# A change to a kernel

A Trainium2 kernel in Tile. Each change is traced through the code before it is run; then its result is given, and at the end why.

## The inputs

From the reference program:

~~~python
D_MODEL = 1024
BATCH = 1
SEQ = 512
DEPTH = 1
BRANCH_WIDTH = D_MODEL
N_BRANCH = 3
EPS = 1e-6
NEG_INF = -1e30
FORCED = 1e4
LRU_WIDTH = BRANCH_WIDTH
LRU_BLOCKS = 8
LRU_BLOCK = LRU_WIDTH // LRU_BLOCKS
CONV_WIDTH = 4
LRU_C = 8.0
NSA_HEADS = 16
NSA_KV_HEADS = 4
NSA_GROUP = NSA_HEADS // NSA_KV_HEADS
NSA_HEAD_DIM = BRANCH_WIDTH // NSA_HEADS
NSA_WIDTH = NSA_HEADS * NSA_HEAD_DIM
CMP_BLOCK = 32
CMP_STRIDE = 16
CMP_HIDDEN = 256
SLC_BLOCK = 64
SLC_TOP_N = 8
SLC_Q_BLOCK = 64
WINDOW = 256
Q_BLOCK = 128
GLA_HEADS = 4
GLA_KEY_WIDTH = D_MODEL // 2
GLA_VALUE_WIDTH = BRANCH_WIDTH
GLA_DK = GLA_KEY_WIDTH // GLA_HEADS
GLA_DV = GLA_VALUE_WIDTH // GLA_HEADS
GLA_GATE_RANK = 16
GLA_TAU = 16.0
GLA_CHUNK = 32
REL_BUCKETS = 32
REL_MAX_EXACT = 16
REL_MAX_DIST = 128
D_FF = -(-8 * D_MODEL // (3 * 256)) * 256
IN_WIDTH = sum(IN_SIZES)
DEPTH_2 = 2
N_MIXERS = 2
SSD_D_INNER = 2 * D_MODEL
SSD_HEAD_DIM = 64
SSD_N_HEADS = SSD_D_INNER // SSD_HEAD_DIM
SSD_N_GROUPS = 4
def setup_inputs(seed=0):
    out = dict(first_inputs(seed))
    for name, value in second_inputs(seed + 1).items():
        if name != "x":
            out[name + "_2"] = value
    return out
def setup_inputs(seed=0):
    import zlib
    import numpy as np
    out = dict(_drawn_inputs(seed))
    spreads = {}
    factors = {'lru_b_gates': 8.0,
     'ssd_conv_b_2': 8.0,
     'ssd_d_2': 8.0,
     'ssd_norm_w_2': 8.0,
     'moe_b_router_group_2': 8.0,
     'moe_b_router_expert_2': 7.078}
    for name, (base, spread) in spreads.items():
        noise = np.random.default_rng([zlib.crc32(name.encode()), seed]).standard_normal(out[name].shape)
        drawn = base * np.exp(spread * noise) if base else spread * noise
        out[name] = jnp.asarray(drawn.astype(out[name].dtype))
    for name, factor in factors.items():
        out[name] = (out[name] * factor).astype(out[name].dtype)
    return out
~~~

## The kernel

This version passes the check below. Parts that the changes do not touch are left out, as marked.

~~~python
import math
from contextlib import ExitStack
import numpy as np
import concourse.bass as bass
import concourse.tile as tile
from concourse import mybir
F = mybir.dt.float32
R = mybir.dt.float32r
BF = mybir.dt.bfloat16
I32 = mybir.dt.int32
U32 = mybir.dt.uint32
AF = mybir.ActivationFunctionType
# ... lines 13 to 17 left out
D = 1024
# ... lines 19 to 38 left out
    for _ in range(n):
# ... lines 40 to 43 left out
        self.t, self.at = t, 0
    def tile(self, shape, dtype, **kw):
        n = int(np.prod(shape[1:]))
        v = self.t[:shape[0], self.at:self.at + n]
        self.at += n
        return v if len(shape) == 2 else v.rearrange("p (a b) -> p a b", b=shape[-1])
class Cols:
    def __init__(self):
        self.parts, self.at, self.n = [], {}, 0
# ... lines 53 to 56 left out
        self.at[name] = (self.n, a.shape[1])
# ... lines 58 to 101 left out
class Slot:
    def __init__(self, base, i):
        pair = lambda name, n, at: [base.in_slot(f"{k}{name}_{i}", i, [128, n], d, 4 * at) for k, d in (("raw", F), ("lo", R))]
# ... lines 105 to 112 left out
class Base:
    SLOTS = 7
    def __init__(self, ctx, tc, a, out):
# ... lines 116 to 118 left out
        self.ps = self.pool(ctx, "ps", space=PSUM)
# ... lines 120 to 124 left out
        self.ident = self.cc("ident")
# ... lines 126 to 131 left out
        nc.alloc_sbuf_tensor("slots", [128, (self.SLOTS + 4) * 2048], F)
        self.slots = [Slot(self, i) for i in range(self.SLOTS)]
        self.order, self.at = range(5), 0
# ... lines 135 to 143 left out
    def pool(self, st, name, bufs=1, **kw):
# ... lines 145 to 149 left out
    def mm(self, name="mm", tag=None):
        tag = tag or next(iter(self.ptags))
        return self.pm.tile([128, 512], F, name=name, tag=tag, bufs=self.ptags[tag])
    def acc(self, name="acc"):
        return self.ps.tile([128, 512], F, name=name, tag="acc", bufs=2)
    def tp(self, name="tp"):
        return self.ps.tile([128, 512], F, name=name, tag="tp", bufs=2)
# ... lines 157 to 160 left out
    def split(self, raw, hi, lo):
        nc = self.nc
        nc.scalar.activation(hi, raw, AF.Copy)
        nc.vector.tensor_tensor(lo, raw, hi, op=OP.subtract)
    def in_slot(self, name, i, shape, dtype, at=0):
        return self.nc.alloc_sbuf_tensor_at(name, shape, dtype, offset=self.slot0 + 8192 * i + at).ap()
    def stage_in(self, name):
        return [self.in_slot(f"{name}{i}", self.SLOTS + 2 * i, [128, 8, 512], R) for i in range(2)]
# ... lines 169 to 171 left out
    def piece(self, segs, r0, kn):
        nc = self.nc
        hi = self.wsp.tile([128, 4, 512], R, name="whi")
        rows = []
        for j, half in enumerate(self.wslot().half):
# ... lines 177 to 186 left out
            nc.scalar.activation(h, t[:, :, :o], AF.Copy)
# ... lines 188 to 190 left out
    def g_fm(self, segs, x, evac, K=8):
        nc = self.nc
        width = sum(n for _, _, n in segs)
        nt = -(-width // 128)
        ps = [None] * nt
        for kc in range(0, K, 4):
            kn = min(4, K - kc)
            hi, lo = self.piece(segs, kc * 128, kn)
            for j in range(nt):
                m = min(128, width - 128 * j)
                if kc == 0:
                    ps[j] = self.mm()
# ... lines 203 to 210 left out
    def g_tm(self, segs, x, evac, K=8, wrow=0, spread=False):
        nc = self.nc
        width = sum(n for _, _, n in segs)
        ps, ws = [None] * 4, {}
# ... lines 215 to 218 left out
        for kc, t in order:
            kn = min(4, K - kc)
            if kc not in ws:
                ws[kc] = self.piece(segs, wrow + kc * 128, kn)
            hi, lo = ws[kc]
            if kc == 0:
                ps[t] = self.mm()
# ... lines 226 to 233 left out
    def g_out(self, w, x, evac, wrow=0):
        nc = self.nc
        ws = [self.piece([(w, 512 * h, 512)], wrow, 4) for h in range(2)]
        for t in range(4):
            for h in range(2):
                ps = self.mm()
# ... lines 240 to 257 left out
    def split2(self, halves):
        nc = self.nc
        hi = self.wsp.tile([128, 8, 256], R, name="whi")
        rows = []
        for j, (t, lo) in enumerate(halves):
# ... lines 263 to 265 left out
            else:
                nc.scalar.activation(h, t, AF.Copy)
# ... lines 268 to 273 left out
    def g_fm2(self, segs, x, evac):
        nc = self.nc
        width = sum(n for _, _, n in segs)
        hi, lo = self.piece2(segs, 0)
        for j in range(-(-width // 128)):
            m = min(128, width - 128 * j)
            ps = self.mm("lin", "lin")
# ... lines 281 to 289 left out
    def g_tm2(self, segs, x, evac):
        nc = self.nc
        width = sum(n for _, _, n in segs)
        hi, lo = self.piece2(segs, 0)
        for t in range(4):
            ps = self.mm("lin", "lin")
# ... lines 296 to 304 left out
    def lin_fm(self, *a, **kw):
        for _ in self.g_fm(*a, **kw):
            pass
    def lin_tm(self, *a, **kw):
        for _ in self.g_tm(*a, **kw):
            pass
    def rsqrt(self, pool, ss, scale, eps, name, r=None):
# ... lines 312 to 314 left out
        r = pool.tile([128, n], F, name=name) if r is None else r
# ... lines 316 to 333 left out
    def load_cols(self, pool, rows, t, name):
# ... lines 335 to 340 left out
        ps = self.tp()
        nc.tensor.transpose(ps[:, :n], t[:n, :], self.ident[:n, :n])
# ... lines 343 to 345 left out
    def transpose_split(self, src, hi, lo, t, res=False):
        nc = self.nc
        c = slice(128 * t, 128 * t + 128)
        for h in range(2):
            ps = self.tp()
            for k in range(4):
                nc.tensor.transpose(ps[:, 128 * k:128 * k + 128], src[:, 512 * h + 128 * k:512 * h + 128 * k + 128], self.ident)
            v = ps.rearrange("p (k t) -> p k t", k=4)
            H, L = hi[:, 4 * h:4 * h + 4, c], lo[:, 4 * h:4 * h + 4, c]
            if res:
                v = v.rearrange("p k (j r) -> p k r j", r=4)
                H, L = (w.rearrange("p k (r j) -> p k r j", r=4) for w in (H, L))
            nc.scalar.activation(H, v, AF.Copy)
            nc.vector.tensor_tensor(L, v, H, op=OP.subtract)
class Block1:
# ... lines 361 to 372 left out
    def block1_in(self, st, hT):
        nc, a = self.nc, self.a
        with ExitStack() as s2:
            p = self.pool(s2, "in0", bufs=2)
            x = p.tile([128, 4, D], F, name="x0", bufs=1)
            g = p.tile([128, D], F, name="g0", bufs=1)
# ... lines 379 to 383 left out
            for t in range(4):
                j = p.tile([128, D], F, name="j0")
                ss = p.tile([128, 1], F, name="ss0", bufs=4)
                nc.scalar.activation(j, x[:, t], AF.Square, accum_out=ss)
                r = self.rsqrt(p, ss, 1.0 / D, 1e-6, "r0")
# ... lines 389 to 405 left out
    def lru(self, hT, yd, side):
# ... lines 407 to 412 left out
        def conv(n, j, T, ps):
# ... lines 414 to 416 left out
            nc.scalar.activation(xp[:, 3:], ps, AF.Copy)
# ... lines 418 to 422 left out
            def gates():
                th = []
                for g in range(2):
                    pg = self.mm("pg", "lg")
# ... lines 427 to 443 left out
        def gate(j, T, ps):
            v = T[3][:, j]
            nc.scalar.activation(v, ps, AF.Copy)
# ... lines 447 to 466 left out
        def run(units):
            for n, _ in enumerate(units):
# ... lines 469 to 478 left out
        for n in range(4):
            T = [p.tile([128, 2, 512], F, name=v, bufs=2) for v in ("t4", "a4", "u4", "g4")]
# ... lines 481 to 483 left out
            run(self.g_fm2([(w_in, 1024 + 256 * n, 256)], x, lambda j, ps: gate(j, T, ps)))
# ... lines 485 to 491 left out
    def nsa_tables(self, st, q):
        nc, a = self.nc, self.a
        p = self.np0 = self.pool(st, "nsa0", side="right")
        self.kcH = p.tile([128, 4, 32], R, name="kcH")
        self.kcL = p.tile([128, 4, 32], R, name="kcL")
        self.vc = p.tile([128, 4, 4, 128], R, name="vc")
# ... lines 498 to 508 left out
        ps = self.tp()
# ... lines 510 to 523 left out
        ps = self.tp()
# ... lines 525 to 537 left out
    def cmp_setup(self, st):
# ... lines 539 to 542 left out
        for ty in range(2):
            pp = self.tp()
            self.nc.tensor.transpose(pp[:64, :32], pos[:, ty], self.ident[:32, :32])
# ... lines 546 to 550 left out
    def cmp_keys(self, x):
        nc = self.nc
        for ty in range(2):
            def ev(j, ps):
                t = self.ckt[ty]
                for h in range(2):
                    s = ps[64 * h:64 * h + 64]
                    v = s.rearrange("p (c j e) -> p e j c", e=2, j=8)
                    nc.scalar.activation(t[0:64, 2 * j + h], v[:, 0], AF.Copy)
                    nc.vector.tensor_copy(t[64:128, 2 * j + h], v[:, 1])
            yield from self.g_fm2([(self.a["w_in"][0], 3072 + 256 * ty, 256)], x, ev)
    def cmp_hidden(self, ty):
        nc, a, q = self.nc, self.a, self.cq
        hid = q.tile([128, 2, 4, 31], F, name=f"hid{ty}")
        w1 = [self.wslot().whole[0].rearrange("p (k f) -> p k f", k=8) for _ in range(2)]
        for jh in range(2):
            nc.sync.dma_start(w1[jh], a["cmp_w1"][0, ty, 1024 * jh:1024 * jh + 1024].rearrange("(j p) f -> p j f", p=128))
        for m in range(2):
            ph = self.mm("ph", "lg")
# ... lines 570 to 587 left out
    def cmp_out(self, ty):
# ... lines 589 to 591 left out
        if ty == 0:
# ... lines 593 to 599 left out
            for e in range(2):
                r = slice(64 * e, 64 * e + 64)
                nc.scalar.activation(self.kcH[r], z, AF.Copy)
                nc.vector.tensor_tensor(self.kcL[r, e::2], z[:, e::2], self.kcH[0:64, e::2], op=OP.subtract)
        else:
# ... lines 605 to 611 left out
            zh = q.tile([32, 4, 64], R, name="zh")
            nc.scalar.activation(zh, z, AF.Copy)
            zl = q.tile([32, 4, 64], R, name="zl")
            nc.vector.tensor_tensor(zl, z, zh, op=OP.subtract)
            for h in range(4):
                r = slice(32 * h, 32 * h + 32)
                nc.scalar.activation(self.vc[r, :, h, 0:64], zh, AF.Copy)
                nc.vector.tensor_copy(self.vc[r, :, h, 64:128], zl)
    def nsa_q(self, g, x):
        Q = self.nQ[g] = self.ngp.tile([128, 4, 512], R, name="Q", bufs=2)
        nc = self.nc
        H, L = (slice(0, 64), slice(64, 128))[::1 - 2 * (g % 2)]
        def ev(j, ps):
            for h in range(2):
                s = ps[64 * h:64 * h + 64]
                hi = Q[H, 2 * j + h]
                nc.scalar.activation(hi, s, AF.Copy, scale=0.125)
                nc.vector.scalar_tensor_tensor(Q[L, 2 * j + h], s, 0.125, hi, op0=OP.mult, op1=OP.subtract)
        yield from self.g_fm2([(self.a["w_in"][0], 2048 + 256 * g, 256)], x, ev)
    def nsa_kv(self, hf, x):
        nc, w_in, p = self.nc, self.a["w_in"][0], self.ngp
        o = hf * 128
        for g in range(2):
            KL = self.nKL[(2 * hf + g) % 3]
            self.nK[2 * hf + g] = p.tile([128, 2, 512], R, name="KH", bufs=3), KL
            nc.gpsimd.memset(KL[64 - 64 * g:128 - 64 * g].bitcast(F), 0.0)
            self.nV[2 * hf + g] = p.tile([128, 4, 2, 128], R, name="V", bufs=3)
        def ev_k(j, ps):
            for g in range(2):
# ... lines 641 to 643 left out
                nc.scalar.activation(KH[r, j], s, AF.Copy)
                nc.vector.tensor_tensor(KL[r, j], s, KH[r, j], op=OP.subtract)
                nc.scalar.activation(KH[64 - 64 * g:128 - 64 * g, j], s, AF.Copy)
        def ev_v(t, ps):
            v = ps[:, 0:256].rearrange("p (y g d) -> p y g d", y=2, g=2)
            for g in range(2):
                V = self.nV[2 * hf + g]
                nc.scalar.activation(V[:, t, :, 0:64], v[:, :, g], AF.Copy)
# ... lines 652 to 654 left out
    def nsa_gates(self, x):
        nc, w_in = self.nc, self.a["w_in"][0]
        def ev(j, ps):
# ... lines 658 to 661 left out
            for t in range(4):
                nc.tensor.transpose(pt[:, 48 * t:48 * t + 48], gt[:, 128 * t:128 * t + 128], self.ident[:48, :48])
# ... lines 664 to 671 left out
    def nsa_cmp(self, g):
        nc, sp = self.nc, self.nsp
        Q = self.nQ[g]
        pc = self.mm("pc", "lg")
# ... lines 676 to 698 left out
    def nsa_a(self, g, b, ty, out):
# ... lines 700 to 709 left out
        L = sp.tile([128, 4], F, name="L", bufs=4)
        S = []
        per = 512 // n if n <= 256 else 1
        for h in range(4):
            at = h % per * n
            if at == 0:
                ps = self.mm("lg", "lg")
# ... lines 717 to 723 left out
            nc.vector.tensor_tensor_reduce(out=s, in0=ps[:, at:at + n], in1=self.ring[h][:, o:o + n], scale=1.0,
                                           scalar=-3.0e38, op0=OP.add, op1=OP.max, accum_out=M[:, h:h + 1])
            S.append(s)
            if h % 2:
                m = slice(h - 1, h + 1)
                nc.vector.tensor_scalar(M[:, m], M[:, m], -1.0, None, op0=OP.mult)
                for i in (h - 1, h):
                    nc.scalar.activation(S[i], S[i], AF.Exp, bias=M[:, i:i + 1], accum_out=L[:, i:i + 1])
# ... lines 732 to 738 left out
    def nsa_pv(self, O, src, V, first):
        nc, tp = self.nc, self.ntp
        pt = self.tp()
        for h in range(4):
            nc.tensor.transpose(pt[:, 128 * h:128 * h + 128], src(h), self.ident)
        ph = tp.tile([128, 512], R, name="ph")
        pl = tp.tile([128, 512], R, name="pl")
# ... lines 746 to 748 left out
    def nsa_pc(self, O, C, g):
        nc, tp = self.nc, self.ntp
        pt = self.tp()
        nc.tensor.transpose(pt[:, 0:128], C, self.ident)
        ph = tp.tile([128, 512], R, name="ph")[:, 0:128]
        pl = tp.tile([128, 512], R, name="pl")[:, 0:128]
# ... lines 755 to 759 left out
    def nsa_c(self, g, b, ty, A, C, yd):
# ... lines 761 to 763 left out
        if ty == 0:
            self.nO = self.acc("O")
            order = [(kb, kb) for kb in range(b + 1)]
        elif b == 0:
# ... lines 768 to 778 left out
        nc.scalar.activation(t, O[64:128], AF.Copy)
        y = self.ny
        nc.scalar.activation(y, O[0:64], AF.Copy)
# ... lines 782 to 785 left out
    def nsa(self, x, yd, fills):
# ... lines 787 to 793 left out
        for _ in self.nsa_a(*steps[0], nxt):
            pass
        for n, (g, b, ty) in enumerate(steps):
# ... lines 797 to 820 left out
            with hp():
                for _ in c:
                    pass
                for _ in after:
# ... lines 825 to 837 left out
    def gla_project(self, h, x, p):
# ... lines 839 to 843 left out
        def ev_qk(j, ps):
            nc.scalar.activation(qk[:, j], ps, AF.Copy, scale=(128.0 ** -0.5, 1.0)[j])
        def ev_v(t, ps):
            nc.scalar.activation(v[:, t], ps[:, :256], AF.Copy)
# ... lines 848 to 854 left out
    def gla_head(self, h, yd):
# ... lines 856 to 859 left out
        pg = self.mm("pg", "lg")
# ... lines 861 to 891 left out
        at = self.mm("at", "lg")
# ... lines 893 to 917 left out
        for c in range(3):
            nc.tensor.transpose(kt[:, 128 * c:128 * c + 128], kD[:, 128 * c:128 * c + 128], self.ident)
        kT = q.tile([128, 3, 128], F, name="kT")
        nc.scalar.activation(kT, kt[:, :384].rearrange("p (c d) -> p c d", c=3), AF.Copy)
        yield
        st = None
        for c in range(4):
# ... lines 925 to 934 left out
            po = self.acc("po")
# ... lines 936 to 940 left out
            nc.scalar.activation(j, po[:, :256], AF.Square, accum_out=ss[:, c:c + 1])
# ... lines 942 to 947 left out
        for e in range(2):
            pt = self.tp()
            for c in range(4):
                nc.tensor.transpose(pt[:, 128 * c:128 * c + 128], y[:, c, 128 * e:128 * e + 128], self.ident)
            t = q.tile([128, 512], F, name="yct")
            nc.scalar.activation(t, pt, AF.Copy)
            nc.sync.dma_start(yd[2 * h + e], t)
    def gla(self, x, yd, proj, extra):
        fill = Fill()
        for h in range(4):
# ... lines 958 to 962 left out
            for _ in self.gla_head(h, yd):
# ... lines 964 to 979 left out
    def merge_branch(self, b, yd, acc, p, th, mh):
        nc, a = self.nc, self.a
        yh = p.tile([128, 8, 512], R, name="yh")
        yl = p.tile([128, 8, 512], R, name="yl")
# ... lines 984 to 987 left out
        for c in range(2):
            def ev(j, ps):
                o = acc[:, 4 * c + j]
# ... lines 991 to 996 left out
                if b == 2:
                    hi, lo = mh[0][:, 4 * c + j], mh[1][:, 4 * c + j]
                    nc.scalar.activation(hi, o, AF.Copy, scale=0.5)
                    nc.vector.scalar_tensor_tensor(lo, o, 0.5, hi, op0=OP.mult, op1=OP.subtract)
            self.lin_fm([(a["w_branch"][0, b], 512 * c, 512)], lambda k: (yh[:, k], yl[:, k]), ev)
    def norm_add(self, p, o, ss, g, x, name, t):
# ... lines 1003 to 1005 left out
        r = self.rsqrt(p, s, 1.0 / D, 1e-6, name)
        nc.vector.scalar_tensor_tensor(o, o, r, g, op0=OP.mult, op1=OP.mult)
        nc.vector.tensor_tensor(x[:, t], x[:, t], o, op=OP.add)
    def block1_out(self, mh, x1, hT):
        nc, a = self.nc, self.a
        with ExitStack() as s2:
            p = self.pool(s2, "out1", bufs=2)
            o = p.tile([128, 4, D], F, name="o1", bufs=1)
            ss = p.tile([128, 8], F, name="o1ss", bufs=1)
            s2_ = p.tile([128, 4], F, name="h2ss", bufs=1)
            g1 = self.row(p, a["norm_g"][0, 1], D, "g1")
            g2 = self.row(p, a["norm_g"][0, 2], D, "g2")
# ... lines 1018 to 1020 left out
            for h in range(2):
                def ev(t, ps):
                    sl = slice(512 * h, 512 * h + 512)
                    nc.scalar.activation(o[:, t, sl], ps, AF.Copy)
                    j = p.tile([128, 512], F, name="j1")
                    nc.scalar.activation(j, ps, AF.Square, accum_out=ss[:, 2 * t + h:2 * t + h + 1])
                    if h == 1:
                        self.norm_add(p, o[:, t], ss, g1, x1, "n1", t)
                        jj = p.tile([128, D], F, name="jj")
                        nc.scalar.activation(jj, x1[:, t], AF.Square, accum_out=s2_[:, t:t + 1])
                        r = self.rsqrt(p, s2_[:, t:t + 1], 1.0 / D, 1e-6, "n2")
# ... lines 1032 to 1035 left out
    def ffn(self, hT, x1):
# ... lines 1037 to 1039 left out
        with ExitStack() as s2:
            p = self.pool(s2, "ffn", bufs=2)
            o = [v[:, t] for v in (self.in_slot(f"o2_{i}", 5 + i, [128, 2, D], F) for i in range(2)) for t in range(2)]
            ss = p.tile([128, 8], F, name="o2ss", bufs=1)
            g3 = self.row(p, a["norm_g"][0, 3], D, "g3")
            for part, (c0, c1) in enumerate(((0, 6), (6, 11))):
                H = {}
                for c in range(c0, c1):
                    sg = [None] * 2
                    def ev(j, ps):
# ... lines 1050 to 1053 left out
                        else:
                            t = sg[j - 2]
                            nc.vector.tensor_tensor(t, t, ps, op=OP.mult)
                            hi = p.tile([128, 512], R, name="hh", bufs=14)
                            lo = p.tile([128, 512], R, name="hl", bufs=14)
                            nc.scalar.activation(hi, t, AF.Copy, scale=0.5)
                            nc.vector.scalar_tensor_tensor(lo, t, 0.5, hi, op0=OP.mult, op1=OP.subtract)
                            H[2 * (c - c0) + j - 2] = (hi, lo)
                    self.lin_fm([(w1, 256 * c, 256), (w1, 2816 + 256 * c, 256)], x, ev)
                for h in range(2):
                    def ev(t, ps):
                        w = o[t][:, 512 * h:512 * h + 512]
                        if part == 0:
                            nc.scalar.activation(w, ps, AF.Copy)
# ... lines 1068 to 1070 left out
                        nc.scalar.activation(j, w, AF.Square, accum_out=ss[:, 2 * t + h:2 * t + h + 1])
                        if h == 1:
                            self.norm_add(p, o[t], ss, g3, x1, "n3", t)
                    self.lin_tm([(w2, 512 * h, 512)], lambda k: H[k], ev, K=2 * (c1 - c0), wrow=256 * c0,
                                spread=part == h == 1)
    def block1(self, st):
# ... lines 1077 to 1080 left out
        with ExitStack() as s1:
# ... lines 1082 to 1085 left out
            with ExitStack() as sb, ExitStack() as sr, ExitStack() as sc:
# ... lines 1087 to 1103 left out
                with ExitStack() as s2:
# ... lines 1105 to 1108 left out
                    with ExitStack() as s3:
# ... lines 1110 to 1112 left out
                        self.nKL = [self.in_slot(f"KL{i}", 4, [128, 2, 512], R, 4096 * i) for i in range(2)]
                        self.nKL.append(self.ngp.tile([128, 2, 512], R, name="KL"))
# ... lines 1115 to 1117 left out
                        for _ in self.cmp_hidden(0):
# ... lines 1119 to 1124 left out
                        for _ in self.cmp_hidden(1):
# ... lines 1126 to 1150 left out
                self.banks(s1, mm=4)
                with ExitStack() as s2:
                    mp = self.pool(s2, "mrg1")
                    mh = [mp.tile([128, 8, 512], R, name=f"mh{i}") for i in range(2)]
                    with ExitStack() as s3:
                        p = self.pool(s3, "mrg2", bufs=1)
                        acc = p.tile([128, 8, 512], F, name="macc")
                        for b in (1, 0, 2):
                            if b == 0:
                                th = [tp.tile([128, 512], F, name="mth", bufs=8) for _ in range(8)]
                                for j, t in enumerate(th):
                                    nc.sync.dma_start(t, td[j])
                            elif b == 2:
                                th = []
                                for _ in self.merge_gates(hT, b, tp, th, self.g_fm, 512):
                                    pass
                            self.merge_branch(b, yd[b], acc, p, th, mh)
                    sr.close()
                    self.xres = self.pool(st, "xres", side="right")
                    x1 = self.xres.tile([128, 4, D], F, name="x1")
# ... lines 1171 to 1174 left out
class Block2:
    ALPHA = 4.0 ** 0.25
    def ln_stats(self, p, x, t, sums, j, out=(None, None)):
        nc = self.nc
        nm = p.tile([128, 1], F, name="lnm", bufs=4) if out[0] is None else out[0]
        nc.vector.tensor_tensor(nm, sums[:, 0:1], sums[:, 1:2], op=OP.add)
        nc.vector.tensor_scalar(nm, nm, -1.0 / D, None, op0=OP.mult)
        ss = p.tile([128, 1], F, name="lnss", bufs=4)
        nc.scalar.activation(j, x[:, t], AF.Square, bias=nm, accum_out=ss)
        return nm, self.rsqrt(p, ss, 1.0 / D, 1e-5, "ln", out[1])
# ... lines 1185 to 1191 left out
    def ssd(self, x):
        nc, a, tc = self.nc, self.a, self.tc
        w = a["ssd_w_in_2"][0]
        with ExitStack() as st:
            self.banks(st, mm=4)
# ... lines 1197 to 1218 left out
            def ev_dt(j, ps):
                z = Scratch(q.tile([128, 2048], F, name="dtz", tag="xsT"))
                r = z.tile([32, 512], F)
                nc.scalar.activation(r, ps[:32], AF.Copy)
                pt = self.tp()
                for c in range(4):
                    nc.tensor.transpose(pt[:, 32 * c:32 * c + 32], r[:, 128 * c:128 * c + 128], self.ident[:32, :32])
# ... lines 1226 to 1248 left out
            def conv(n, ps, out):
                xp = q1.tile([128, 515], F, name="xp")
                nc.gpsimd.memset(xp[:, :3], 0.0)
                nc.scalar.activation(xp[:, 3:], ps, AF.Copy)
# ... lines 1253 to 1263 left out
            def project(g):
# ... lines 1265 to 1276 left out
                for c in range(4):
                    nc.tensor.transpose(pt[:, 128 * c:128 * c + 128], BT[:, 128 * c:128 * c + 128], self.ident)
                nc.scalar.activation(Bt, pt.rearrange("p (c n) -> p c n", c=4), AF.Copy)
            def prep(g, c):
# ... lines 1281 to 1291 left out
                for j in range(4):
                    nc.tensor.transpose(px[:, 128 * j:128 * j + 128], xsT[:, j, cl], self.ident)
                xs = q1.tile([128, 512], F, name="xs")
                nc.scalar.activation(xs, px, AF.Copy)
# ... lines 1296 to 1307 left out
            def main(g, c, pre, state, y):
# ... lines 1309 to 1322 left out
                if c:
                    yo = self.acc("yo")
# ... lines 1325 to 1327 left out
                yd = self.acc("yd")
# ... lines 1329 to 1333 left out
            yh, yl = (self.in_slot(n, 5 + i, [128, 4, 512], R) for i, n in enumerate(("ssd_yh", "ssd_yl")))
            def zgate(g, y):
                nwr = q.tile([128, 512], F, name="nwr", bufs=1)
                self.bc_row(nwr, a["ssd_norm_w_2"][0, 512 * g:512 * g + 512])
                def ev_z(t, ps):
# ... lines 1339 to 1343 left out
                    nc.scalar.activation(z, y[:, t], AF.Square, accum_out=ss)
# ... lines 1345 to 1347 left out
            def finish(g, y):
                for t in range(4):
                    c = slice(128 * t, 128 * t + 128)
                    pt = self.tp()
                    for j in range(4):
                        nc.tensor.transpose(pt[:, 128 * j:128 * j + 128], y[:, t, 128 * j:128 * j + 128], self.ident)
                    v = pt.rearrange("p (j t) -> p j t", j=4)
                    nc.scalar.activation(yh[:, :, c], v, AF.Copy)
                    nc.vector.tensor_tensor(yl[:, :, c], v, yh[:, :, c], op=OP.subtract)
            def out_proj(g):
                def ev_o(t, h, ps):
# ... lines 1359 to 1362 left out
                    nc.vector.scalar_tensor_tensor(xv, xv, 1.0, ps, op0=OP.mult, op1=OP.add, accum_out=sums[:, t, h:h + 1])
                yield from self.g_out(a["ssd_w_out_2"][0], lambda k: (yh[:, k], yl[:, k]), ev_o, wrow=512 * g)
            fill = Fill()
            for _ in project(0):
# ... lines 1367 to 1394 left out
            lny = q.tile([128, 2, D], F, name="lny", tag="ssy", bufs=1)
            self.route_with(out_proj(3), x, 0, sums, q, lambda n: xt[:, n % 4].rearrange("p (k t) -> p k t", k=4),
                            lambda t: q.tile([128, D], BF, name="lnj", tag="zt", bufs=1),
                            lny)
class Attn:
# ... lines 1400 to 1402 left out
        ps = a["positions_2"]
# ... lines 1404 to 1434 left out
    def att_tile(self, x, t, stats):
# ... lines 1436 to 1439 left out
        ps = self.mm("v0")
# ... lines 1441 to 1446 left out
        nc.scalar.activation(self.aT[0]["V"][:, t], ps, AF.Copy)
    def att(self, x):
        nc, a = self.nc, self.a
        w = a["attn_w_qkv_2"][0]
        with ExitStack() as st:
# ... lines 1452 to 1470 left out
            for g, nxt in ((0, [self.att_qk(2, w, xx, cos, sin), self.att_v(2, w, xx)]),
# ... lines 1472 to 1475 left out
                for k, (i, h) in enumerate(steps):
                    T = self.att_a(g, *steps[k + 1], ML[g]) if k < 7 else None
                    fill.step(n)
                    if h == 0:
                        U = self.acc("U")
                    self.att_c(g, i, h, S, U)
                    if h == 1:
                        nc.scalar.activation(u[g][:, i], U, AF.Copy)
# ... lines 1484 to 1503 left out
            for k, (i, h) in enumerate(steps):
                if h == 0:
                    U = self.acc("U")
                self.att_c(1, i, h, Ss[k], U)
                if h == 1:
# ... lines 1509 to 1511 left out
                    for b in range(4):
                        nc.tensor.transpose(pb[:, 128 * b:128 * b + 128], u[0][:, b, 128 * i:128 * i + 128], self.ident)
                    y4 = y[:, i].rearrange("p (b j r) -> p b j r", b=4, r=4)
                    for b in range(4):
                        nc.scalar.activation(y4[:, b], pb.rearrange("p (b r j) -> p b j r", b=4, r=4)[:, b], AF.Copy)
            mh, ml = big("moh", "qT", dt=R), big("mol", "kT", dt=R)
            for j in range(4):
                pa = self.tp()
                for i in range(4):
                    nc.tensor.transpose(pa[:, 128 * i:128 * i + 128], u1[:, i, 128 * j:128 * j + 128], self.ident)
# ... lines 1522 to 1524 left out
            lny = big("lny", "kT", (128, 2, D))
            sums = p.tile([128, 4, 2], F, name="lnsum")
            def ev_o(t, h, ps):
                xv = x[:, t, 512 * h:512 * h + 512]
                nc.vector.scalar_tensor_tensor(xv, xv, self.ALPHA, ps, op0=OP.mult, op1=OP.add, accum_out=sums[:, t, h:h + 1])
            s1.close()
            self.route_begin()
            self.route_with(self.g_out(a["attn_w_o_2"][0], lambda k: (mh[:, k], ml[:, k]), ev_o), x, 1, sums, p2,
                            lambda n: p2.tile([128, 4, 128], F, name="xt", tag="rs"),
                            lambda t: p2.tile([128, D], BF, name="lnj", tag="sS", bufs=4),
                            lny)
    def att_qk(self, g, w, xx, cos, sin):
        nc, p2 = self.nc, self.ap2
        mask = [(i + 8) % 16 if i < 16 else i for i in range(32)]
        for which, name in enumerate(("qT", "kT")):
            dst = self.aT[g][name] = self.ap1.tile([128, 4, 512], F, name=name, tag=name)
            for half in range(2):
                def ev(j, ps):
                    d = dst[:, 2 * half + j]
                    s = p2.tile([128, 512], F, name="rs", tag="rs")
                    nc.scalar.activation(s, ps, AF.Copy, scale=(0.125, 1.0)[which])
# ... lines 1546 to 1555 left out
    def att_v(self, g, w, xx):
        nc = self.nc
        V = self.aT[g]["V"] = self.ap0.tile([128, 4, 512], F, name="V", tag="V")
        for half in range(2):
            def ev(j, ps):
                s = self.ap2.tile([128, 512], F, name="rv", tag="rs")
                nc.scalar.activation(s.rearrange("p (r b j) -> p b r j", b=4, r=4),
                                     ps.rearrange("p (b r j) -> p b r j", b=4, r=4), AF.Copy)
                pt = self.tp()
                for r in range(4):
                    nc.tensor.transpose(pt[:, 128 * r:128 * r + 128], s[:, 128 * r:128 * r + 128], self.ident)
# ... lines 1567 to 1569 left out
    def att_a(self, g, i, par, ML, S=None):
# ... lines 1571 to 1580 left out
        for h0 in range(0, 4, per):
            ps = self.mm("sc", "lg")
            s = S if S is not None else p2.tile([128, 512], F, name="sS", tag="sS", bufs=4)
# ... lines 1584 to 1587 left out
            for hh in range(per):
                h = 2 * (h0 + hh) + par
                c = slice(N * hh, N * hh + N)
                nc.vector.tensor_tensor_reduce(out=s[:, c], in0=ps[:, c], in1=mk, scale=1.0, scalar=-3.0e38,
                                               op0=OP.add, op1=OP.max, accum_out=ML[:, i, 0, h:h + 1])
# ... lines 1593 to 1595 left out
        for h in out:
            nc.scalar.activation(out[h], out[h], AF.Exp, bias=nm[:, h // 2:h // 2 + 1], accum_out=ML[:, i, 1, h:h + 1])
        return out
    def att_c(self, g, i, par, S, U):
# ... lines 1600 to 1603 left out
        for h0 in range(0, 4, per):
            hs = [2 * (h0 + hh) + par for hh in range(per)]
            pt = self.tp()
            for n, h in enumerate(hs):
                for b in range(nk):
                    c = 128 * (nk * n + b)
                    nc.tensor.transpose(pt[:, c:c + 128], S[h][:, 128 * b:128 * b + 128], self.ident)
            pT = p2.tile([128, 512], F, name="pT")
            if (h0 // per + par) % 2:
                nc.scalar.activation(pT, pt, AF.Copy)
# ... lines 1614 to 1650 left out
class Moe:
    CAP = 64
    def moe_setup(self):
        nc, a, p = self.nc, self.a, self.xres
        self.routers = []
        with ExitStack() as st:
# ... lines 1657 to 1659 left out
            for i in range(2):
# ... lines 1661 to 1673 left out
                ps = self.acc()
# ... lines 1675 to 1684 left out
        self.gate = [p.tile([128, 4], F, name=f"gate{k}") for k in range(2)]
# ... lines 1686 to 1690 left out
        nc.gpsimd.tensor_tensor(self.lt16[:, 0], self.cc("le"), self.ident, op=OP.subtract)
        nc.gpsimd.memset(self.lt16[:, 1], 1.0)
    def route_begin(self):
# ... lines 1694 to 1696 left out
        self.OH = p.tile([128, 4, 256], R, name="OHr")
        self.lnst = p.tile([128, 4, 2], F, name="lnst")
    def route_with(self, units, x, i, sums, p, xt, junk, y):
        self.X2 = [self.in_slot(f"X{i}_{t}", self.SLOTS + t, [128, 2, 8, 128], R) for t in range(4)]
        pl = {}
        for n, _ in enumerate(units):
# ... lines 1703 to 1716 left out
    def router_half(self, x, i, n, xt, pl):
        nc = self.nc
        wr, _ = self.routers[i]
        t, h = n // 2, n % 2
        if h == 0:
            pl[t] = self.acc("pl")
        ps = self.tp()
        for k in range(4):
            nc.tensor.transpose(ps[:, 128 * k:128 * k + 128], x[:, t, 512 * h + 128 * k:512 * h + 128 * k + 128], self.ident)
        v = xt(n)
        nc.scalar.activation(v, ps.rearrange("p (k t) -> p k t", k=4), AF.Copy)
# ... lines 1728 to 1730 left out
    def route_tile(self, x, i, t, pl, p, y):
        nc = self.nc
        _, br = self.routers[i]
# ... lines 1734 to 1753 left out
        nc.scalar.activation(X[:, 0], z, AF.Copy)
# ... lines 1755 to 1767 left out
    def moe_gates(self, p):
# ... lines 1769 to 1777 left out
        g0, g1 = self.gate
# ... lines 1779 to 1781 left out
    def moe_values(self, p, keep):
# ... lines 1783 to 1786 left out
        pt(ga, self.oh[0], b32(self.gate[0]), op=OP.mult)
        pt(gb, self.oh[1], b32(self.gate[1]), op=OP.mult)
        pt(ga, ga, gb, op=OP.add)
        self.val = keep.tile([128, 4, 32, 3], R, name="val")
# ... lines 1791 to 1793 left out
        self.val2 = keep.tile([128, 4, 2, 4], R, name="val2")
        for k in range(2):
            for c in (0, 3):
                nc.gpsimd.tensor_copy(self.val2[:, :, k, c], self.cc("tokv"))
            nc.gpsimd.tensor_copy(self.val2[:, :, k, 1], self.gate[k])
            pt(self.val2[:, :, k, 2], self.gate[k], self.val2[:, :, k, 1], op=OP.subtract)
# ... lines 1800 to 1806 left out
        buf, at = p.tile([128, 512], F, name="spill", tag="hid"), [0]
# ... lines 1808 to 1840 left out
    def mload(self, src):
        n, self.mcount = self.mcount % (len(self.order) + self.mpool), self.mcount + 1
        if n < len(self.order):
            halves = [t for t, _ in self.slots[self.order[n]].half]
        elif n < len(self.order) + 2:
            t = self.wsp.tile([128, 2, 1024], F, name="mrawp", tag="whi")
            halves = [t[:, j] for j in range(2)]
        else:
            t = self.mraw.tile([128, 2, 1024], F, name="mraw")
# ... lines 1850 to 1868 left out
    def experts_up(self, piece, XG, n=2, between=lambda: None):
        nc = self.nc
        out = []
        for which in range(2):
            ps = self.mm()
            for h in range(2):
                w = [piece() for _ in range(n)]
# ... lines 1876 to 1880 left out
            between()
            out.append(ps)
        return out
    def experts_mid(self, ps, n=2):
        nc, q = self.nc, self.mq
        r = slice(0, 64 * n)
        g, u = (v[r] for v in ps)
        th = q.tile([128, 512], F, name="mth")[r]
        nc.scalar.activation(th, g, AF.Tanh, scale=0.5)
        nc.vector.scalar_tensor_tensor(th, th, 1.0, g, op0=OP.add, op1=OP.mult)
        h = q.tile([128, 4, 128], F, name="hid")[r]
        v = lambda t: t.rearrange("s (p j) -> s j p", j=4)
        nc.vector.scalar_tensor_tensor(h, v(th), 0.5, v(u), op0=OP.mult, op1=OP.mult)
        pt = self.tp()
        for j in range(4):
            nc.tensor.transpose(pt[:, 128 * j:128 * j + 64 * n], h[:, j], self.ident[r, r])
        H = q.tile([128, 4, 128], F, name="H", bufs=2)[:, :, r]
        nc.scalar.activation(H, pt.rearrange("p (j s) -> p j s", j=4)[:, :, r], AF.Copy)
        return H
    def experts_down(self, piece, H, gate, n=2, between=lambda: None):
        nc = self.nc
        r = slice(0, 64 * n)
        py = [self.mm("py0"), self.mm("py1")]
        for h in range(2):
            w = [piece() for _ in range(n)]
            for k in range(2):
                for c in range(2):
                    for u in reversed(range(n)):
                        s = slice(64 * u, 64 * u + 64)
                        nc.tensor.matmul(py[c][s], lhsT=H[:, 2 * h + k, s], rhs=w[u][2 * k + c],
                                         start=(h == k == 0), stop=(h == k == 1), skip_group_check=True,
                                         tile_position=(0, 64 * u))
        between()
        yy = self.myy.tile([128, 2, D], R, name="yy")
        for c in range(2):
            s = slice(512 * c, 512 * c + 512)
            nc.scalar.activation(yy[r, 0, s], py[c][r], AF.Copy, scale=gate)
            nc.vector.scalar_tensor_tensor(yy[r, 1, s], py[c][r], gate, yy[r, 0, s], op0=OP.mult, op1=OP.subtract)
        return yy
    def slots_sel(self, rows, tok):
# ... lines 1921 to 1939 stand in the diff
                    nc.vector.tensor_tensor(x[:, t, s], x[:, t, s], ps, op=OP.add)
                else:
                    nc.vector.scalar_tensor_tensor(x[:, t, s], x[:, t, s], alpha, ps, op0=OP.mult, op1=OP.add)
                yield
            if done:
                done(t)
    def moe_overflow(self, i, x, X2, wg, wu, wd):
        nc, tc, q = self.nc, self.tc, self.mq
        n = nc.values_load(self.etab[0:1, 16:17], min_val=0, max_val=15)
        with tc.For_i(0, n) as j:
            e = nc.sync.value_load(self.etab[0:1, bass.ds(j, 1)], min_val=0, max_val=31)
            W = q.tile([128, 4, 4, 128], R, name="XGo", tag="XG", bufs=2)
            eq = [W[:, :, 0, 0:64], W[:, :, 0, 64:128]]
# ... lines 1953 to 1959 left out
            for k in range(8):
                ps = self.acc("xg")
                for hl in range(2):
                    for t in range(4):
                        nc.tensor.matmul(ps[:, 0:64], lhsT=X2[t][:, hl, k], rhs=OH[:, t],
                                         start=(hl == t == 0), stop=(hl == 1 and t == 3))
                nc.scalar.activation(XG[:, k, 0:64], ps[:, 0:64], AF.Identity, bias=self.gcol[:, i, 1, k:k + 1],
                                     scale=self.gcol[:, i, 0, k:k + 1])
            ps = self.tp()
            m = 0
            for k in range(2):
                for t in range(4):
                    nc.tensor.matmul(ps[0:64, 0:4], lhsT=eq[k][:, t], rhs=self.val2[:, t, k], start=(m == 0), stop=(m == 7))
                    m += 1
            tg = q.tile([128, 2], F, name="otg")
            self.token_gate(tg[0:64, 0:1], tg[0:64, 1:2], ps[0:64, 0:1], ps[0:64, 1:2], ps[0:64, 2:3])
            src = self.mviews(wg[bass.ds(e, 1)], wu[bass.ds(e, 1)], wd[bass.ds(e, 1)])
            piece = lambda: self.mload(src.pop(0))
            H = self.experts_mid(self.experts_up(piece, lambda k, u: XG[:, k, 0:64], 1), 1)
            yy = self.experts_down(piece, H, tg[0:64, 1:2], 1)
            for _ in self.combine(x, [(slice(0, 64), yy, self.slots_sel(slice(0, 64), tg[:, 0:1]))]):
                pass
    def token_gate(self, tok, gate, v, gh, gl):
        nc = self.nc
        nc.vector.tensor_scalar(tok, v, -1.0, 1024.0, op0=OP.mult, op1=OP.add)
        nc.vector.tensor_copy(gate, gh)
        nc.vector.tensor_tensor(gate, gate, gl, op=OP.add)
    def gather0(self, i):
        nc = self.nc
        xg = self.mq.tile([128, 8, 256], F, name="XG", bufs=2)
        ps = [self.mm() for _ in range(4)]
        s = lambda k: ps[k // 2][:, 256 * (k % 2):256 * (k % 2) + 256]
        for t in range(4):
            for k in range(8):
                for hl in range(2):
# ... lines 1995 to 2001 left out
    def gather(self, i, e, out):
# ... lines 2003 to 2008 left out
        for k in range(8):
            if k % 2 == 0:
                ps = self.acc("xg")
# ... lines 2012 to 2037 left out
    def norm_in(self, x, i):
        rows, y = (self.myy.tile([128, 2, D], F, name=n, tag="yy") for n in ("lnin", "lniny"))
# ... lines 2040 to 2044 left out
    def moe(self, x, i, done, ahead=None, begin=None):
        nc, a, tc = self.nc, self.a, self.tc
        wg, wu, wd = a["moe_w_gate_2"][i], a["moe_w_up_2"][i], a["moe_w_down_2"][i]
        with self.rst, ExitStack() as st:
            self.order, self.mpool, self.mcount = range(self.SLOTS), 2 + self.BUFS, 0
            sw = st.enter_context(ExitStack())
            self.mraw = self.pool(sw, "mraw", bufs=self.BUFS)
# ... lines 2052 to 2059 left out
            self.banks(st, mm=4)
            p = self.pool(st, "moe1", side="right")
            self.msum = p.tile([128, 4, 2], F, name="lnsum")
# ... lines 2063 to 2067 left out
            with ExitStack() as s1:
                self.myy = self.pool(s1, "myy", bufs=3, side="right")
# ... lines 2070 to 2075 left out
                def between():
# ... lines 2077 to 2083 left out
                    elif (n - 5) % 6 in (0, 2, 3, 5):
# ... lines 2085 to 2087 left out
                group = []
                H = None
                for c in range(17):
                    if c < 16:
# ... lines 2092 to 2096 left out
                        ps = self.experts_up(self.mpiece, lambda k, u: xg[:, k, 128 * (c % 2) + 64 * u:128 * (c % 2) + 64 * u + 64],
                                             between=between)
                    else:
                        cq.flush()
                        rows = self.myy.tile([128, 2, D], F, name="lnrows", tag="yy")
                        for n, v in enumerate((a["ln_g_2"][i, 1], a["ln_b_2"][i, 1])):
                            self.bc_row(rows[:, n], v)
                    if c:
                        yy = self.experts_down(self.mpiece, H, self.gt[:, c - 1:c], between=between)
                        group.append((slice(0, 128), yy, self.slots_sel(slice(0, 128), self.tok[:, c - 1:c])))
                    if c < 16:
                        H = self.experts_mid(ps)
                    if c == 1:
                        nq.flush()
                        self.moe_spill(p, q)
                    if c == 16:
                        self.order, self.mpool, self.mcount = range(5), 0, 0
                        if ahead:
                            ahead()
                        self.moe_overflow(i, x, self.X2, wg, wu, wd)
# ... lines 2117 to 2130 stand in the diff
        self.block1(self.ctx)
        x = self.x
        self.second = self.nc.vector
        self.ssd(x)
        with ExitStack() as st:
            self.moe(x, 0, lambda t, st: self.att_tile(x, t, st), self.att_ahead, lambda: self.att_begin(st))
            self.att(x)
        o = self.out[0].rearrange("(t p) f -> p t f", p=128)
        self.moe(x, 1, lambda t, st: self.nc.sync.dma_start(o[:, t], x[:, t]))
_INS = ["x", "rel_table", "norm_g", "w_in", "conv_w", "conv_b", "lru_w_gates", "lru_b_gates", "lru_lambda", "cmp_pos",
        "cmp_w1", "cmp_w2", "gla_wa2", "gla_ba", "gla_norm", "w_branch", "w_out", "w_ffn_in", "w_ffn_out",
        "positions_2", "ssd_w_in_2", "ssd_conv_w_2", "ssd_conv_b_2", "ssd_dt_bias_2", "ssd_a_log_2", "ssd_d_2",
# ... lines 2143 to 2145 left out
def kernel(**inputs):
# ... lines 2147 to 2155 left out
    out = nc.dram_tensor("out_0_dram", (1, S, D), F, kind="ExternalOutput").ap()
# ... lines 2157 to 2160 left out
~~~

## The check

Each version is built for the chip and then run in the instruction-level simulator with its race detector on. The run must end, and the outputs must be finite and agree with the reference within bounds. A version can fail by a data race, a semaphore race, a deadlock, NaN or inf, wrong values, a read of memory that it has not written, or a refusal by the build. The simulator fills memory that was never written with NaN and refuses most reads of bytes that still belong to an earlier tile. Tile gives a tile its slot at its first write; tiles of one tag take their slots in the order in which the code first writes them, while other ready work may be reordered; a deadlock over slots is found when the kernel is built.

## Change 1, to the kernel above

~~~diff
--- before.py
+++ after.py
@@ -1921,19 +1921,23 @@
         sel = self.mq.tile([128, 512], R, name="sel", bufs=3)
         self.nc.vector.tensor_scalar(sel[rows], self.iota[rows], tok[rows], None, op0=OP.is_equal)
         return sel
-    def combine(self, x, group, alpha=1.0, done=None):
+    def combine(self, x, group, alpha=1.0, done=None, through=False):
         nc = self.nc
         for t in range(4):
             for h in range(2):
                 s = slice(512 * h, 512 * h + 512)
-                ps = self.acc("cmb")
+                ps = self.mm("cmb") if through and t % 2 == 0 else self.acc("cmb")
                 n = 0
+                if through:
+                    nc.tensor.matmul(ps, lhsT=self.ident, rhs=x[:, t, s], start=True, stop=False)
                 for rows, yy, sel in group:
                     for hl in range(2):
                         nc.tensor.matmul(ps, lhsT=sel[rows, 128 * t:128 * t + 128], rhs=yy[rows, hl, s],
-                                         start=(n == 0), stop=(n == 2 * len(group) - 1))
+                                         start=(n == 0 and not through), stop=(n == 2 * len(group) - 1))
                         n += 1
-                if done:
+                if through:
+                    nc.scalar.activation(x[:, t, s], ps, AF.Copy, accum_out=self.msum[:, t, h:h + 1])
+                elif done:
                     nc.vector.scalar_tensor_tensor(x[:, t, s], x[:, t, s], alpha, ps, op0=OP.mult, op1=OP.add,
                                                    accum_out=self.msum[:, t, h:h + 1])
                 elif alpha == 1.0:
@@ -2117,14 +2121,14 @@
                         sw.close()
                         if begin:
                             begin()
-                    elif c and (c % 2 == 0 or c == 15):
+                    elif c and c % 2 == 0:
                         cq.add(self.combine(x, group, self.ALPHA if c == 2 else 1.0))
                         group = []
                 def norm(t):
                     st = self.ln_stats(q, x, t, self.msum[:, t], q.tile([128, D], BF, name="lnj", tag="mth"))
                     self.ln_apply(x, t, st, rows[:, 0], rows[:, 1], q.tile([128, D], F, name="lny", tag="XG", bufs=2))
                     done(t, st)
-                for _ in self.combine(x, group, 1.0, norm):
+                for _ in self.combine(x, group, 1.0, norm, through=i == 1):
                     pass
 class Kernel(Base, Block1, Block2, Attn, Moe):
     def run(self):
~~~

### Trace

1. The diff, in order.
 - `combine` gains `through`. For even `t` the PSUM tile then comes from `self.mm("cmb")`, otherwise from `self.acc("cmb")` (2 buffers).
 - With `through`, a matmul of `self.ident` with `x[:, t, s]` opens the PSUM group, and the first `sel` matmul has `start=False`.
 - With `through`, a ScalarE Copy with `accum_out` into `self.msum` replaces the VectorE add.
 - In `moe`, `elif c and (c % 2 == 0 or c == 15)` becomes `elif c and c % 2 == 0`. This touches `group`, and so the tags `yy` and `sel`.
 - The last `combine` gets `through=i == 1`.

2. Does the identity matmul have the right shape and accumulation? `self.ident` is used as the [128,128] operand of transposes. `x[:, t, s]` is [128,512], and the PSUM tile is [128,512] F, one bank. The result ident.T @ x is x.
 - The opener has `start=True, stop=False`. The next matmul has `start=(n == 0 and not through)`, which is False, and the last has `stop` at `n == 2 * len(group) - 1`.
 - By the Trainium skill's PSUM page, `first_mm` clears the bits of its bank, overwrites and sets them, and later matmuls without it add. The group is x + sum, and the default `alpha` of 1.0 is passed, so the arithmetic closes.

3. Is the evacuation legal and ordered? ScalarE reads PSUM and writes SBUF fp32 `x[:, t, s]`, with `accum_out` into a [128,1] column of `self.msum`. The same form appears in `nc.scalar.activation(j, x[:, t], AF.Square, accum_out=ss)`.
 - The write of x follows the opener's read of x through `ps`: the copy waits for the group's last matmul, and matmuls complete in order. `norm` then reads `self.msum[:, t]`, with both columns written for h=0 and h=1 before `done(t)`. Tile tracks these accesses.

4. Does `self.mm("cmb")` take a bank that someone holds? `mm` uses the first key of `ptags`, and `self.banks(st, mm=4)` stands above it. The up and down projections have had `ps` and `py` consumed by `experts_mid` and `experts_down` by then. Each `cmb` tile is freed by its copy. No standing holder is printed.

5. The flush condition, run by hand. Every trip with c ≥ 1 appends one `(slice(0, 128), yy, sel)`.
 - c=1: group [yy1]. c=2: [yy1, yy2], handed to `cq`, group emptied, and so on to c=14: [yy13, yy14] handed over.
 - c=15, before: [yy15] handed to `cq` as a single, group emptied. After: 15 is odd, so nothing is handed over, and yy15 stays in `group`.
 - c=16: the branch `if c == 16:` is taken, so the `elif` is not reached. Before, the last group was [yy16]. After, it is [yy15, yy16].
 - Is any expert pair lost or counted twice? No: yy15 is merely added in the last combine, with 4 matmuls and `stop` at n=3. The ALPHA scaling stays at c=2. The values close.

6. How many `yy` slots does this hold? `self.myy = self.pool(s1, "myy", bufs=3, side="right")`. The tag `yy` is used by `experts_down` (`self.myy.tile([128, 2, D], R, name="yy")`) and by `rows = self.myy.tile([128, 2, D], F, name="lnrows", tag="yy")`.
 - c=14: the combine of yy13 and yy14 is queued. c=15: yy15 takes the third slot. So far 3, which fits.
 - c=16, first the `else` arm: `cq.flush()` emits the pending combine, so yy13 and yy14 can be released. `rows` is then first written by `self.bc_row` and takes one of those slots.
 - c=16, then `experts_down` writes yy16 into the other. Holders: yy15, rows, yy16. All three slots are occupied.
 - c=16, then `self.moe_overflow(i, x, self.X2, wg, wu, wd)`. Inside its `tc.For_i(0, n)` it calls `yy = self.experts_down(piece, H, tg[0:64, 1:2], 1)`, which writes a fourth tile of tag `yy` in the same pool.

7. Can one of the three holders be released before that fourth write? `rows` is read in `norm`, within the last `combine`, after the overflow. yy16 is read in that last combine too. yy15 was formerly read by the combine queued at c=15 and emitted by `cq.flush()`; it is now read only by the last combine, written after `moe_overflow`.
 - Could the last combine's matmuls be pulled ahead of the overflow? With i=1 each group opens with a read of `x[:, t, s]`, which the overflow's own `self.combine(x, ...)` writes first. With i=0 the groups evacuate by adding onto the same x, so they depend on the overflow's write; only two `acc` tiles exist for eight (t, h) groups, so the yy reads cannot all run ahead. The last combine also stands beyond the `For_i`.
 - So the overflow's yy waits for a slot, each slot waits for the last combine, and that waits for the overflow. This is a cycle.

8. Does the runtime trip count matter? `n` is loaded with `min_val=0, max_val=15`, so the body is built whether or not it runs, and the slot is assigned at build time. The data cannot rescue it. The first `moe` call, i=0, already meets it, since the flush change does not depend on `through`.

9. Is the old count consistent with the passing code? Before: at `cq.flush()` yy15 is combined and released; then rows, yy16 and the overflow's yy make exactly 3. The three buffers are just enough, and the change adds one holder.

10. The tag `sel`, `bufs=3`: after the change sel15, sel16 and the overflow's sel are 3, which fits. This closes by count.

11. Weighing: the identity opener, the ScalarE evacuation and the mm banks hold up on the printed lines. The dropped flush at c=15 leaves four live `yy` tiles for three slots, on every schedule, at the overflow of the first `moe`. The forecast is a slot deadlock, found when the kernel is built.

Verdict before the run: it deadlocks (chance of passing: 4 in 100).

### Result

The version deadlocked.

~~~text
DeadlockException: Deadlock detected!
Tile yy_17013 (needed by I-16840, BassTileLoopBlock from kernel.py::1953) is waiting for a slot of tag 'yy' (without tag= or offset=, a tile's tag is its name) of pool 'myy' (bufs=3); all of that tag's slots are held by lnrows_16786, yy_16743, yy_16815.
If the tiles on a line above must be live at the same time, raise bufs= for their tag or give some of them another tag.
  line 2161, in kernel: with tile.TileContext(nc, schedule_with_timeline_sim=True) as tc, ExitStack() as ctx:
~~~

## Trying a fix

Steps 6 and 7 found this. The message's `lnrows_16786`, `yy_16743` and `yy_16815` are their `rows`, yy15 and yy16, filling `bufs=3`; `yy_17013` is the overflow's tile. The narrowed `elif` set it off: yy15 must again be consumed before `moe_overflow`.

~~~diff
--- before.py
+++ after.py
@@ -2122,5 +2122,5 @@
                         if begin:
                             begin()
-                    elif c and c % 2 == 0:
+                    elif c and (c % 2 == 0 or c == 15):
                         cq.add(self.combine(x, group, self.ALPHA if c == 2 else 1.0))
                         group = []
~~~

At c=15 yy15 is queued, and `cq.flush()` emits its last read before `rows` is written. Then `rows`, yy16 and the overflow's tile make three, as in the passing version, with no added space. The identity opener and the ScalarE copy with its row sum stay for i=1. The remaining risk is there: they have not run yet, an fp32 opener shares a group with float32r matmuls, and `mm` tiles are used in a new place. Both looked sound in the trace. Chance of passing: 87 in 100.

The patched version passed the check.

The run confirms that three slots suffice once yy15 is read before the overflow. The identity opener, the ScalarE copy and the `mm` tiles passed with it; the patched version was not run on a chip. The patch cures the fault and gives up one part of the change, the shared last combine of yy15 and yy16. Another place to mend is the tag `yy` itself, by giving the overflow's tile a slot elsewhere. That `cq.flush()` emits every queued combine rests on left-out lines, since the code behind `cq` is not printed; the pass agrees with it.

## Why change 1 failed

The rule, which the check's message states, is that tiles of one tag that must be live at the same time cannot outnumber its `bufs`. Before the change, the clause `or c == 15` protected these lines: it queued the single entry of that trip, so its last reader was emitted ahead of `moe_overflow`.

On a chip. The build stops while the instructions are being ordered, so no program exists and nothing reaches a chip.

The trace in hindsight. The forecast was right. Step 6 decided it by counting four tiles for three slots, and step 7 closed the cycle. The counts of steps 5, 6 and 9 that decide the case hold: the last group holds two entries, hence 4 `sel` matmuls with `stop` at n=3 (the identity opener comes on top for i=1), and the old schedule needs exactly three slots. Step 4 rested partly on left-out lines, since the body of `banks` and the keys of `ptags` are not printed. The doubts of steps 2 to 4, about the identity opener, the ScalarE evacuation and the `mm` tiles, are settled for this check by the patched version, which keeps those lines. Step 6 is incomplete where it names the users of tag `yy`: `norm_in` also draws `lnin` and `lniny` from it, but the message shows neither among the holders, so the count stands.

To carry over. When a change delays the last reader of a tile past later code, count the live tiles of its tag at each later first write, including other names sharing the tag and tiles inside a dynamic loop, against `bufs`.
